# A change to a kernel

A Trainium2 kernel in raw Bass. Each change is traced through the code before it is run; then its result is given, and at the end why.

## The inputs

From the reference program:

~~~python
D_MODEL = 1024
BATCH = 1
SEQ = 512
DEPTH = 2
HEAD_DIM = 64
N_MIXERS = 4
MIX_W = D_MODEL // N_MIXERS
HEADS_PER_MIXER = MIX_W // HEAD_DIM
N_MIX_HEADS = N_MIXERS * HEADS_PER_MIXER
N_IN_PIECES = 11
IN_COLS = N_IN_PIECES * MIX_W
BLOCK = 128
SGU_CHUNK = 128
DILATED_PATTERNS = ((128, 1), (512, 4), (2048, 16))
CONV_WIDTH = 3
PEER_HEADS = 8
PEER_N_KEYS = 128
PEER_N_EXPERTS = PEER_N_KEYS * PEER_N_KEYS
PEER_HALF = 128
PEER_QUERY_DIM = 2 * PEER_HALF
PEER_TOPK = 16
PEER_TOKEN_CHUNK = 128
RMS_EPS = 1e-6
NEG = -1e30
kernel_name = "hybrid_sgu_dilated_conv_stickbreak_peer"
_drawn_inputs = setup_inputs
def setup_inputs(seed: int = 0) -> dict:
    key = jax.random.key(seed)
    ks = jax.random.split(key, 20)
    f32 = jnp.float32
    nrm = lambda k, shape, s: jax.random.normal(k, shape, f32) * s
    gain = lambda k, shape: 1.0 + 0.02 * jax.random.normal(k, shape, f32)
    return {
        "x": jax.random.normal(ks[0], (BATCH, SEQ, D_MODEL), f32),
        "g_mix_norm": gain(ks[1], (DEPTH, D_MODEL)),
        "w_in": nrm(ks[2], (DEPTH, D_MODEL, IN_COLS), D_MODEL ** -0.5),
        "w_sgu": nrm(ks[3], (DEPTH, HEADS_PER_MIXER, SGU_CHUNK, SGU_CHUNK), SGU_CHUNK ** -0.5),
        "b_sgu": gain(ks[4], (DEPTH, HEADS_PER_MIXER, SGU_CHUNK)),
        "g_sgu_v": gain(ks[5], (DEPTH, MIX_W)),
        "g_q_dil": gain(ks[6], (DEPTH, HEAD_DIM)),
        "g_k_dil": gain(ks[7], (DEPTH, HEAD_DIM)),
        "conv_w": nrm(ks[8], (DEPTH, CONV_WIDTH, MIX_W), CONV_WIDTH ** -0.5),
        "g_q_sb": gain(ks[9], (DEPTH, HEAD_DIM)),
        "g_k_sb": gain(ks[10], (DEPTH, HEAD_DIM)),
        "g_head_out": gain(ks[11], (DEPTH, D_MODEL)),
        "w_out": nrm(ks[12], (DEPTH, D_MODEL, D_MODEL), D_MODEL ** -0.5),
        "g_ffn_norm": gain(ks[13], (DEPTH, D_MODEL)),
        "w_peer_q": nrm(ks[14], (DEPTH, D_MODEL, PEER_HEADS * PEER_QUERY_DIM), D_MODEL ** -0.5),
        "peer_sub_keys": nrm(ks[15], (DEPTH, PEER_HEADS, 2, PEER_N_KEYS, PEER_HALF), PEER_HALF ** -0.5),
        "peer_u": nrm(ks[16], (DEPTH, PEER_N_EXPERTS, D_MODEL), D_MODEL ** -0.5),
        "peer_v": nrm(ks[17], (DEPTH, PEER_N_EXPERTS, D_MODEL), PEER_HEADS ** -0.5),
    }
def setup_inputs(seed=0):
    import zlib
    import numpy as np
    out = dict(_drawn_inputs(seed))
    spreads = {}
    factors = {'b_sgu': 4.161,
     'g_sgu_v': 3.565,
     'g_q_dil': 2.987,
     'g_k_dil': 2.895,
     'g_q_sb': 3.794,
     'g_k_sb': 3.767}
    for name, (base, spread) in spreads.items():
        noise = np.random.default_rng([zlib.crc32(name.encode()), seed]).standard_normal(out[name].shape)
        drawn = base * np.exp(spread * noise) if base else spread * noise
        out[name] = __import__('jax').numpy.asarray(drawn.astype(out[name].dtype))
    for name, factor in factors.items():
        out[name] = (out[name] * factor).astype(out[name].dtype)
    return out
~~~

## The kernel

This version passes the check below. Parts that the changes do not touch are left out, as marked.

~~~python
from contextlib import ExitStack
import numpy as np
import concourse.bass as bass
from concourse import mybir
F32 = mybir.dt.float32
U32 = mybir.dt.uint32
I32 = mybir.dt.int32
ALU = mybir.AluOpType
ACT = mybir.ActivationFunctionType
AX = mybir.AxisListType
P = 128
D = 1024
SEQ = 512
DEPTH = 2
NC = SEQ // P
STEPS = DEPTH * NC
KD = D // P
H, HD = 4, 64
MW = H * HD
PW = 256
N_IN, N_OUT, N_Q = 11, D // PW, 8
PH, TOPK = 8, 16
SLOTS = PH * TOPK
HEADS = STEPS * PH
EPS = 1e-6
NEG = -1e30
FAR = 1e33
SLOPES = [2.0 ** (-8.0 * (h + 1) / H) for h in range(H)]
LOWEST = -3.0e38
ROOT_MAGIC = 0x5F3759DF
# ... lines 31 to 114 stand in the diff
TOP_NO = {(s, h): n for (_, s, h), n in numbers("dve", "top pairs").items()}
QUERY_NO = {(s, h): n for (_, s, h), n in numbers("act", "queries").items()}
NORM_NO = {(part, s): n for (part, s, _), n in numbers("dve", "norm1", "qk", "sgu in", "cat", "norm2").items()}
NORMED_NO = {(part, s): n for (part, s, _), n in numbers("dve", "norm1", "cat", "norm2").items()}
PSO_NO = {key: n for n, key in enumerate(
    k for k in numbers("pe", "dil out", "sgu", "sums", "stick out") if k[0] != "dil out" or k[2] == 0)}
PSS_LIST = list(numbers("pe", "scores", "logits", "key scores"))
HN_LIST = [(part, s) for part, s, _ in numbers("dve", "norm1", "qk", "sgu in", "cat", "norm2")]
BATCH_NO, _batches = {}, 0
# ... lines 124 to 137 stand in the diff
    return sum(V_NO[K, k][0] == by for K in range(J) for k in range(TOPK))
C_ID, C_TRI, C_ONE, C_DELTA = 0, P, 2 * P, 3 * P
C_MULT = C_DELTA + SEQ
C_STRICT = C_MULT + SEQ
# ... lines 142 to 145 left out
def constants():
    c = np.zeros((P, C_WIDTH), np.float32)
    row, col = np.arange(P)[:, None], np.arange(P)[None, :]
# ... lines 149 to 152 left out
    mult = ((delta >= 0) & (delta <= 128)).astype(np.float32) + ((delta >= 0) & (delta % 4 == 0)) \
        + ((delta >= 0) & (delta % 16 == 0))
    c[:, C_DELTA:C_DELTA + SEQ] = np.where(mult > 0, delta, FAR)
    c[:, C_MULT:C_MULT + SEQ] = mult
    c[:, C_STRICT:C_STRICT + P] = row < col
    c[:, C_NEG:C_NEG + P] = np.where(row < col, 0.0, NEG)
# ... lines 159 to 173 stand in the diff
    plan = gather_plan()
    at = {g: q for q, g in enumerate(plan)}
    with ExitStack() as ctx:
        def sb(name, shape, dt=F32):
# ... lines 178 to 183 left out
        ring = sb("ring", [P, NB, D])
# ... lines 185 to 192 left out
        hn = sb("hn", [P, D])
        hT = sb("hT", [P, KD, 2 * P])
        htok = sb("htok", [P, NS, D])
# ... lines 196 to 205 left out
        cat = sb("cat", [P, 4, MW])
# ... lines 207 to 218 left out
        stick = tmq[:].rearrange("p j a (b w) -> p (j a b w)", w=MW).rearrange("p (c w) -> p c w", w=SEQ)
# ... lines 220 to 228 left out
        si = sb("si", [P, 2, TOPK], U32)
        top = sb("top", [P, TOPK])
# ... lines 231 to 233 left out
        gate = sb("gate", [P, NS, SLOTS])
        gsum = sb("gsum", [P, 1])
        rsum = sb("rsum", [P, 1])
        adot = sb("adot", [P, 2, TOPK])
        gl = sb("gl", [P, TOPK])
        wgt = sb("wgt", [P, 2, TOPK])
        diag = sb("diag", [P, ND, P])
        psY = ps("psY", [P, D])
        psP = ps("psP", [P, 2, 512])
        psT = ps("psT", [P, 2, 512])
        psS = ps("psS", [P, 512])
        psO = ps("psO", [P, 512])
        ident = cst[:, C_ID:C_ID + P]
# ... lines 247 to 249 left out
        s_par = sem("params_loaded")
# ... lines 251 to 290 left out
        cat_squared = sem("cat_squared")
        dotted = sem("dotted")
        a_gelu = sem("a_gelu")
        w_ready = sem("w_ready")
        diag_ready = sem("diag_ready")
        v_used = sem("v_used")
        vx_used = sem("vx_used")
        x_done = sem("x_done")
# ... lines 299 to 373 left out
        N_PAR, N_LATE = 9 * 16, 16
# ... lines 375 to 394 left out
        def landed(eng, g):
            q = at[g]
            eng.wait_ge(g_landed[q % NB], 16 * (q // NB + 1))
        @block.scalar
        def _(act):
# ... lines 400 to 427 left out
            def front(s, part, i):
# ... lines 429 to 530 left out
                elif part == "queries":
# ... lines 532 to 539 left out
                    nc.scalar.activation(qT[:, Q % 2, :, :n * P], psP[:, G % 2, :n * PW].rearrange("p (b t) -> p b t", b=2),
                                         ACT.Copy).then_inc(psp_act, 1)
                elif part == "key scores":
                    T = TOP_NO[s, i]
                    if T >= 2:
                        act.wait_ge(idx_ready, T - 1)
                    act.wait_ge(s_scores, T + 1)
                    if i == 0:
                        act.wait_ge(sum_ready, uses_before(GROUP_OF[s][-1] + 1))
                    nc.scalar.activation(sc[:, T % 2].rearrange("p a b -> p (a b)"), psS[:, :2 * P],
                                         ACT.Copy).then_inc(s_taken, 1)
                elif part == "gate exp":
                    T = TOP_NO[s, i]
                    act.wait_ge(idx_ready, T + 1)
                    if T:
# ... lines 555 to 580 stand in the diff
                if b >= 2:
                    pe.wait_ge(tp_taken, b - 1)
                for i, src in enumerate(srcs):
                    last = nc.tensor.transpose(psT[:, b % 2, i * P:(i + 1) * P], src, ident)
                last.then_inc(tp_ready, 1)
            def project(s, i, half):
                G, n = PIECE_NO[s, i], len(GROUP_OF[s])
                w, there, value, _ = piece_at(G)
# ... lines 589 to 593 left out
                if CB <= i < N_IN or i >= N_IN + N_OUT:
                    for k in range(KD):
                        last = nc.tensor.matmul(bank[:, half * n * P:(half + 1) * n * P], w[:, k, half * P:(half + 1) * P],
                                                hT[:, k, :n * P], start=(k == 0), stop=(k == KD - 1))
                elif half < n:
                    for k in range(KD):
                        last = nc.tensor.matmul(bank[:, half * PW:(half + 1) * PW], hT[:, k, half * P:(half + 1) * P], w[:, k],
# ... lines 601 to 629 left out
            def front(s, part, i):
# ... lines 631 to 665 left out
                elif part == "sums":
# ... lines 667 to 670 left out
                    if i:
                        last = nc.tensor.matmul(psO[:], cst[:, C_ONE:C_ONE + P], later[:], start=False, stop=True)
                    last.then_inc(sum_ready, 1)
                elif part == "stick out":
                    pe.wait_ge(sticked, uses_before(s + 1))
                    pso_wait("stick out", s, 0)
                    for h in range(H):
                        for j in range(c + 1):
                            last = nc.tensor.matmul(psO[:, h * HD:(h + 1) * HD], stick[:, j, h * P:(h + 1) * P],
                                                    vs[:, j, h * HD:(h + 1) * HD], start=(j == 0), stop=(j == c))
                    last.then_inc(sb_out, 1)
                elif part == "sgu":
                    pe.wait_ge(sgu_in, s + 1)
                    pso_wait("sgu", s, 0)
                    for h in range(H):
                        last = nc.tensor.matmul(psO[:, h * HD:(h + 1) * HD], sgw[:, h], tms[:, j, 1, h * HD:(h + 1) * HD],
                                                start=True, stop=True)
                    last.then_inc(sgu_out, 1)
# ... lines 689 to 691 left out
                elif part == "key scores":
                    a = GROUP_OF[s][0]
                    pe.wait_ge(sub_in, 16 * (GROUP_LIST.index(GROUP_OF[s]) + 1))
                    pe.wait_ge(*psp_freed(PIECE_NO[a, N_IN + N_OUT + i]))
                    wait_for(pe, pss_free("key scores", s, i))
                    for b in range(2):
                        last = nc.tensor.matmul(psS[:, b * P:(b + 1) * P], qT[:, QUERY_NO[a, i] % 2, b, j * P:(j + 1) * P],
# ... lines 699 to 724 stand in the diff
            made = [0]
            def link(ins):
                after(mark(ins))
            def mark(ins):
# ... lines 729 to 744 left out
            def top16(lists):
                first = [mark(v.max(values[:, 0:8], src)) for src, values, _, _ in lists]
                rest = []
# ... lines 748 to 751 left out
                last = []
# ... lines 753 to 759 left out
            found = [0]
            def across_heads(o):
                return cst[:, o:o + P].unsqueeze(1).broadcast_to([P, H, P])
            def front(s, part, i):
                l, c = divmod(s, NC)
                j = GROUP_OF[s].index(s)
                n = NORM_NO.get((part, s), 0) + 1
                if part == "norm1":
                    if c == 0:
                        dve.wait_ge(s_par, N_PAR * (l + 1))
                    root(n, 1, D)
                    v.tensor_scalar(hn[:], x[:, c], rs[:, 0:1], None, ALU.mult).then_inc(normed, 1)
                elif part == "qk":
                    dve.wait_ge(qk_squared, s + 1)
                    v.tensor_reduce(ss[:], sq[:].rearrange("p (h d) -> p h d", d=HD), AX.X, ALU.add).then_inc(sumsq, 1)
                    root(n, 16, HD)
                    hv = hn[:].rearrange("p (h d) -> p h d", d=HD)
# ... lines 777 to 780 left out
                    v.tensor_scalar(q, q, HD ** -0.5, None, ALU.mult).then_inc(qk_done, 1)
# ... lines 782 to 829 left out
                elif part == "exponent":
# ... lines 831 to 833 left out
                    v.tensor_tensor(z, z, psO[:], ALU.subtract).then_inc(pso_free, 1)
                    dve.wait_ge(pso_free, PSO_NO["sums", s, i] + 1)
                    if i == 0:
                        link(v.tensor_scalar(z, z, 0.0, None, ALU.min))
                        z4 = z.rearrange("p (h q) -> p h q", q=P)
                        v.tensor_tensor(z4, z4, across_heads(C_NEG), ALU.add).then_inc(lesser, 1)
                    else:
# ... lines 841 to 846 stand in the diff
                        dve.wait_ge(s_late, N_LATE * (l + 1))
                        mark(v.tensor_tensor(sgw[:], sgw[:], across_heads(C_TRIL), ALU.mult))
                    dve.wait_ge(v_squared, s + 1)
                    v.tensor_reduce(ss[:, :H], sq[:, :MW].rearrange("p (h d) -> p h d", d=HD), AX.X, ALU.add).then_inc(sumsq, 1)
                    root(n, H, HD)
                    vv = tms[:, j, 1].rearrange("p (h d) -> p h d", d=HD)
                    link(v.tensor_tensor(vv, vv, per_head(rs, H), ALU.mult))
# ... lines 854 to 859 stand in the diff
                                                      in1=tms[:, j, 0, o], op0=ALU.add, op1=ALU.mult)
                    last.then_inc(pso_free, 1)
                elif part == "conv":
                    dve.wait_ge(*psp_freed(PIECE_NO[GROUP_OF[s][0], N_IN - 1]))
# ... lines 864 to 868 left out
                    if s:
                        dve.wait_ge(tp_ready, BATCH_NO["conv", s - 1, 0] + 1)
# ... lines 871 to 883 left out
                elif part == "out":
                    G, n = PIECE_NO[s, N_IN + i], len(GROUP_OF[s])
                    dve.wait_ge(piece_ready, G + 1)
                    xs = x[:, c:c + n, i * PW:(i + 1) * PW]
# ... lines 888 to 927 left out
                elif part == "gate":
# ... lines 929 to 931 left out
                    v.tensor_scalar(g, g, rsum[:], None, ALU.mult).then_inc(gate_ready, 1)
                if part == "stick out":
                    dve.wait_ge(tp_taken, BATCH_NO["conv", s, 0] + 1)
                    dve.wait_ge(pso_free, PSO_NO["stick out", s, 0] + 1)
                    dve.sem_inc(cat_sq, 1)
                if part == "out" and i == N_OUT - 1:
                    dve.wait_ge(psp_dve, psp_freed(PIECE_NO[s, N_IN + i])[1])
                    dve.sem_inc(x_mixed, len(GROUP_OF[s]))
            def add_peer(s):
                dve.wait_ge(v_used, v_rows(PH * (s + 1), 0))
# ... lines 942 to 978 stand in the diff
    from concourse.bass_utils import run_bass_kernel_spmd
    def pieces(w):
        w = np.asarray(w)
        return w.reshape(DEPTH, KD, P, -1, PW).transpose(0, 3, 2, 1, 4)
# ... lines 983 to 1002 left out
    for name, a in ins.items():
        a = np.ascontiguousarray(a)
        arrays["in_" + name] = a
        args.append(nc.dram_tensor("in_" + name, a.shape, mybir.dt.from_np(a.dtype), kind="ExternalInput").ap())
    args.append(nc.dram_tensor("out", (SEQ, D), F32, kind="ExternalOutput").ap())
# ... lines 1008 to 1010 left out
~~~

## The check

Each version is built for the chip and then run in the instruction-level simulator with its race detector on. The run must end, and the outputs must be finite and agree with the reference within bounds. A version can fail by a data race, a semaphore race, a deadlock, NaN or inf, wrong values, a read of memory that it has not written, or a refusal by the build. The simulator fills memory that was never written with NaN and refuses most reads of bytes that still belong to an earlier tile.

## Change 1, to the kernel above

~~~diff
--- before.py
+++ after.py
@@ -31,84 +31,426 @@
 NEWTON = 3
 IN_ORDER = [2, 3, 8, 9, 4, 10, 0, 1, 5, 6, 7]
 DV, BV, SU, SV, CB = 4, 5, 6, 7, 8
-NB = 20
+NB = 19
 W_EARLY = N_IN + N_OUT
 NW = 2
-ND = 4
+ND = 12
 NS = 3
-GROUPS = [((0,), -72, 1.0, 1.0), ((1,), 22, 1.0, 0.95), ((2, 3), 126, 0.7, 1.2), ((4, 5), 336, 1.15, 1.3),
-          ((6, 7), 594, 0.97, 1.5)]
+def gather_plan():
+    plan = []
+    for J in range(HEADS + 1):
+        for k in range(TOPK):
+            if J < HEADS:
+                plan.append(("u", J, k))
+            if J >= 1:
+                plan.append(("v", J - 1, k))
+    return plan
+GROUPS = [((0,), -72, 1.0, 1.0), ((1,), 2, 0.95, 0.95), ((2, 3), 126, 0.9, 1.15), ((4, 5), 340, 1.2, 1.25),
+          ((6, 7), 600, 1.1, 1.5)]
 GROUP_LIST = [steps for steps, *_ in GROUPS]
 GROUP_OF = {s: steps for steps, *_ in GROUPS for s in steps}
-def mixer_parts(s, at):
-    end = 20 + 6 * (s % NC + 1)
-    p = [("act", at + t, part, 0) for t, part in
-         ((14.5, "v squares"), (19, "conv taken"), (end + 2, "cat squares"), (end + 5, "catT"))]
-    p += [("pe", at + t, part, 0) for t, part in ((18, "conv"), (21, "sgu"), (end, "stick out"), (end + 4, "catT"))]
-    p += [("dve", at + t, part, 0) for t, part in
-          ((16.5, "sgu in"), (15, "conv"), (19.5, "dil out"), (22, "sgu"), (end + 1, "stick out"), (end + 3, "cat"))]
-    for h in range(H):
-        o = at + 4 * h
-        p += [("pe", o, "scores", h), ("dve", o + 1, "bias", h), ("act", o + 2, "dil exp", h),
-              ("dve", o + 3, "weigh", h), ("pe", o + 4, "dil T", h), ("act", o + 5, "dil taken", h),
-              ("pe", o + 6, "dil out", h)]
-    for i in range(s % NC + 1):
-        o = at + 20 + 6 * i
-        p += [("pe", o, "logits", i), ("act", o + 1, "logits", i), ("dve", o + 2, "softplus", i),
-              ("pe", o + 3, "sums", i), ("dve", o + 4, "exponent", i), ("act", o + 5, "stick exp", i)]
-    return p, at + end
-def top_parts(at):
-    return [("pe", at, "key scores"), ("act", at + 0.5, "key scores"), ("dve", at + 1, "top keys"),
-            ("dve", at + 2, "top pairs"), ("dve", at + 2.75, "top index"), ("act", at + 3.5, "gate exp"),
-            ("dve", at + 4.5, "gate")]
-def front_parts(steps):
+SLOT_US, ROW_US = 2.65, 1.33
+U_SLACK, V_SLACK, X_SLACK = 5.0, 5.0, 9.0
+MARGIN = 1.0
+def front_times(steps):
     p, a, n = [], steps[0], len(steps)
-    def add(parts, s):
-        p.extend((eng, t, part, s, i) for eng, t, part, i in parts)
     for j, s in enumerate(steps):
         o = 4 * j
-        add([("act", o, "norm1", 0), ("dve", o + 1, "norm1", 0), ("pe", o + 2, "hT1", 0), ("act", o + 3, "hT1", 0)], s)
-    start = 4 * n
+        p += [(o, "act", "norm1", s, 0), (o + 1, "dve", "norm1", s, 0), (o + 2, "pe", "hT1", s, 0), (o + 3, "act", "hT1", s, 0)]
     for i in range(N_IN):
-        o = start + 2 * n * i
-        add([("pe", o, "piece", i), ("pe", o + n / 2, "rest of piece", i), ("act", o + 1.25 * n, "piece", i)], a)
+        o = 4 * n + 2 * n * i
+        p += [(o, "pe", "piece", a, i), (o + n / 2, "pe", "rest of piece", a, i), (o + 1.5 * n, "act", "piece", a, i)]
     for j, s in enumerate(steps):
-        o = start + 8 * n + 6 * j
-        add([("act", o, "qk squares", 0), ("dve", o + 1, "qk", 0), ("pe", o + 3, "qk", 0), ("act", o + 4, "qk taken", 0)], s)
+        o = 12 * n + 6 * j
+        p += [(o, "act", "qk squares", s, 0), (o + 1, "dve", "qk", s, 0), (o + 3, "pe", "qk", s, 0), (o + 4, "act", "qk taken", s, 0)]
     out = 18 if n == 1 else 50
     for s in steps:
-        parts, out = mixer_parts(s, out)
-        add(parts, s)
+        for h in range(H):
+            o = out + 4 * h
+            p += [(o, "pe", "scores", s, h), (o + 1, "dve", "bias", s, h), (o + 2, "act", "dil exp", s, h),
+                  (o + 3, "dve", "weigh", s, h), (o + 4, "pe", "dil T", s, h), (o + 5, "act", "dil taken", s, h),
+                  (o + 6, "pe", "dil out", s, h)]
+        p += [(out + 14.5, "act", "v squares", s, 0), (out + 15, "dve", "conv", s, 0), (out + 16.5, "dve", "sgu in", s, 0),
+              (out + 18, "pe", "conv", s, 0), (out + 19, "act", "conv taken", s, 0), (out + 19.5, "dve", "dil out", s, 0),
+              (out + 21, "pe", "sgu", s, 0), (out + 22, "dve", "sgu", s, 0)]
+        for i in range(s % NC + 1):
+            o = out + 20 + 6 * i
+            p += [(o, "pe", "logits", s, i), (o + 1, "act", "logits", s, i), (o + 2, "dve", "softplus", s, i),
+                  (o + 3, "pe", "sums", s, i), (o + 4, "dve", "exponent", s, i), (o + 5, "act", "stick exp", s, i)]
+        out += 20 + 6 * (s % NC + 1)
+        p += [(out, "pe", "stick out", s, 0), (out + 1, "dve", "stick out", s, 0), (out + 2, "act", "cat squares", s, 0),
+              (out + 3, "dve", "cat", s, 0), (out + 4, "pe", "catT", s, 0), (out + 5, "act", "catT", s, 0)]
     out += 6
     gap = 1.5 if n == 1 else 2 * n
     for i in range(N_OUT):
         o = out + gap * i
-        add([("pe", o, "piece", N_IN + i), ("pe", o + n / 2, "rest of piece", N_IN + i), ("dve", o + 1.25 * n, "out", i)], a)
+        p += [(o, "pe", "piece", a, N_IN + i), (o + n / 2, "pe", "rest of piece", a, N_IN + i), (o + 1.5 * n, "dve", "out", a, i)]
     second = out + N_OUT * gap - 1
     for j, s in enumerate(steps):
         o = second + 4 * j
-        add([("act", o, "norm2", 0), ("dve", o + 1, "norm2", 0), ("pe", o + 2, "hT2", 0), ("act", o + 3, "hT2", 0)], s)
+        p += [(o, "act", "norm2", s, 0), (o + 1, "dve", "norm2", s, 0), (o + 2, "pe", "hT2", s, 0), (o + 3, "act", "hT2", s, 0)]
     top = second + 4 * n
     for h in range(PH):
         o = top + (5 * n - n // 2) * h
-        add([("pe", o, "piece", N_IN + N_OUT + h), ("pe", o + n / 2, "rest of piece", N_IN + N_OUT + h),
-             ("act", o + 1.25 * n, "queries", h)], a)
+        p += [(o, "pe", "piece", a, N_IN + N_OUT + h), (o + n / 2, "pe", "rest of piece", a, N_IN + N_OUT + h),
+              (o + 1.25 * n, "act", "queries", a, h)]
         for j, s in enumerate(steps):
-            p.extend((eng, t, part, s, h) for eng, t, part in top_parts(o + 1.25 * n + 1 + 4 * j))
+            o1 = o + 1.25 * n + 1 + 4 * j
+            p += [(o1, "pe", "key scores", s, h), (o1 + 0.5, "act", "key scores", s, h), (o1 + 1, "dve", "top keys", s, h),
+                  (o1 + 2, "dve", "top pairs", s, h), (o1 + 2.75, "dve", "top index", s, h), (o1 + 3.5, "act", "gate exp", s, h),
+                  (o1 + 4.5, "dve", "gate", s, h)]
     return p, top
-def part_tables():
-    tables = {"act": [], "pe": [], "dve": []}
+def cost(eng, part, s, i):
+    n, w = len(GROUP_OF[s]), s % NC + 1
+    if part in ("piece", "rest of piece"):
+        if eng == "act":
+            return 0.3 * n
+        whole = CB <= i < N_IN or i >= N_IN + N_OUT
+        return 3.5 * n / 2 if whole or n == 2 else 3.5 if part == "piece" else 0.0
+    return {"pe": {"hT1": 1.1, "qk": 1.1, "catT": 1.1, "hT2": 1.1, "scores": 0.25 * w, "dil T": 0.15 * w, "dil out": 0.15 * w,
+                   "conv": 0.3, "sgu": 0.5, "logits": 1.2, "sums": 0.9 if i == 0 else 1.75, "stick out": 0.5 * w,
+                   "key scores": 0.5},
+            "act": {"norm1": 1.2, "norm2": 1.2, "hT1": 2.4, "catT": 2.4, "hT2": 1.1, "qk squares": 1.1, "qk taken": 1.3,
+                    "v squares": 0.4, "dil exp": 0.3 + 0.1 * w, "dil taken": 0.2 + 0.1 * w, "logits": 3.6, "stick exp": 0.7,
+                    "conv taken": 0.4, "cat squares": 1.1, "queries": 0.6, "key scores": 0.4, "gate exp": 1.7},
+            "dve": {"norm1": 2.9, "qk": 6.6, "bias": 0.3 + 0.3 * w, "weigh": 0.2 + 0.15 * w, "dil out": 0.6, "softplus": 1.3,
+                    "exponent": 1.2, "stick out": 0.4, "sgu in": 3.2, "sgu": 0.7, "conv": 2.6, "cat": 4.6, "out": 0.35 * n,
+                    "norm2": 4.4, "top keys": 3.0, "top pairs": 2.8, "top index": 2.9, "gate": 0.5}}[eng][part]
+def needs(eng, part, s, i):
+    S, a, n, c, l = GROUP_OF[s], GROUP_OF[s][0], len(GROUP_OF[s]), s % NC, s // NC
+    last, g = S[-1], GROUP_LIST.index(S)
+    d = []
+    before = GROUP_LIST[g - 1] if g else None
+    first_q = N_IN + N_OUT
+    heads = [(t, h) for h in range(PH) for t in S]
+    one_back, two_back = [(heads[heads.index((s, i)) - b] if (s, i) in heads and heads.index((s, i)) >= b else None) for b in (1, 2)]
+    if (eng, part) == ("act", "norm1"):
+        if l:
+            d += [("dve", "x", s - NC, 0)]
+        if before:
+            d += [("act", "hT2", before[-1], 0)]
+    elif part == "hT1":
+        d += [("dve", "norm1", s, 0)] if eng == "pe" else [("pe", "hT1", s, 0)]
+        if before:
+            d += [("pe", "rest of piece", before[0], first_q + PH - 1)]
+            if a == NC:
+                d += [("dve", "top index", before[-1], PH - 1)]
+    elif (eng, part) == ("dve", "norm1"):
+        d += [("act", "norm1", s, 0)]
+    elif (eng, part) == ("pe", "piece"):
+        taken = "hT1" if i < N_IN else "catT" if i < first_q else "hT2"
+        d += [("act", taken, t, 0) for t in S] + [("load", a, i)]
+    elif (eng, part) == ("pe", "rest of piece"):
+        d += [("pe", "piece", s, i)]
+    elif (eng, part) == ("act", "piece"):
+        d += [("pe", "rest of piece", s, i)]
+        if before and i == 0:
+            d += [("dve", "top index", before[-1], PH - 1)]
+    elif part == "qk squares":
+        d += [("act", "piece", a, 3)]
+    elif part == "qk":
+        d += [("act", "qk squares", s, 0)] if eng == "dve" else [("dve", "qk", s, 0)]
+    elif part == "qk taken":
+        d += [("pe", "qk", s, 0)]
+    elif part == "scores":
+        d += [("act", "qk taken", s, 0)]
+        if s:
+            d += [("act", "stick exp", s - 1, (s - 1) % NC)]
+    elif part == "bias":
+        d += [("pe", "scores", s, i)]
+        if i >= 2:
+            d += [("pe", "dil T", s, i - 2)]
+        elif s:
+            d += [("act", "stick exp", s - 1, (s - 1) % NC), ("dve", "dil out", s - 1, 0)]
+    elif part == "dil exp":
+        d += [("dve", "bias", s, i)]
+    elif part == "weigh":
+        d += [("act", "dil exp", s, i)]
+    elif part == "dil T":
+        d += [("dve", "weigh", s, i)]
+    elif part == "dil taken":
+        d += [("pe", "dil T", s, i)]
+        if i >= 2:
+            d += [("pe", "dil out", s, i - 2)]
+    elif (eng, part) == ("pe", "dil out"):
+        d += [("act", "dil taken", s, i), ("act", "piece", a, DV)]
+    elif (eng, part) == ("dve", "dil out"):
+        d += [("pe", "dil out", s, H - 1), ("dve", "weigh", s, H - 1)]
+        if s:
+            d += [("dve", "cat" if s != a else "norm2", s - 1, 0)]
+    elif part == "v squares":
+        d += [("act", "piece", a, SV)]
+    elif part == "sgu in":
+        d += [("act", "v squares", s, 0)]
+    elif part == "sgu":
+        d += [("dve", "sgu in", s, 0)] if eng == "pe" else [("pe", "sgu", s, 0)]
+        if s:
+            d += [("dve", "cat" if s != a else "norm2", s - 1, 0)]
+    elif part == "conv":
+        d += [("act", "piece", a, N_IN - 1)] if eng == "dve" else [("dve", "conv", s, 0)]
+        if s:
+            d += [("pe", "conv", s - 1, 0) if eng == "dve" else ("dve", "cat" if s != a else "norm2", s - 1, 0)]
+    elif part == "conv taken":
+        d += [("pe", "conv", s, 0)]
+        if s:
+            d += [("dve", "cat" if s != a else "norm2", s - 1, 0)]
+    elif part == "logits":
+        d += [("act", "qk taken", s, 0), ("pe", "dil out", s, H - 1)] if eng == "pe" else [("pe", "logits", s, i), ("pe", "dil out", s, H - 1),
+                                                            ("act", "piece", a, BV), ("dve", "weigh", s, H - 1)]
+        if eng == "act" and i >= 2:
+            d += [("act", "stick exp", s, i - 2), ("dve", "softplus", s, i - 1), ("pe", "sums", s, i - 2)]
+    elif part == "softplus":
+        d += [("act", "logits", s, i)]
+        if i:
+            d += [("pe", "sums", s, i - 1)]
+    elif part == "sums":
+        d += [("dve", "softplus", s, i)]
+    elif part == "exponent":
+        d += [("pe", "sums", s, i)]
+    elif part == "stick exp":
+        d += [("dve", "exponent", s, i), ("dve", "qk", last, 0)]
+    elif (eng, part) == ("pe", "stick out"):
+        d += [("act", "stick exp", s, c)]
+    elif (eng, part) == ("dve", "stick out"):
+        d += [("pe", "stick out", s, 0), ("act", "conv taken", s, 0), ("dve", "sgu", s, 0), ("dve", "dil out", s, 0)]
+    elif part == "cat squares":
+        d += [("dve", "stick out", s, 0)]
+    elif part == "cat":
+        d += [("act", "cat squares", s, 0)]
+    elif part == "catT":
+        d += [("dve", "cat", s, 0)] if eng == "pe" else [("pe", "catT", s, 0), ("pe", "rest of piece", a, N_IN - 1)]
+    elif part == "out":
+        d += [("pe", "rest of piece", s, N_IN + i)]
+    elif part == "norm2":
+        d += [("dve", "out", a, N_OUT - 1)] if eng == "act" else [("act", "norm2", s, 0)]
+        if eng == "dve" and s >= NS:
+            d += [("u", PH * (s - NS + 1) - 1, TOPK - 1)]
+    elif part == "hT2":
+        d += [("dve", "norm2", s, 0)] if eng == "pe" else [("pe", "hT2", s, 0), ("pe", "rest of piece", a, first_q - 1)]
+    elif part == "queries":
+        d += [("pe", "rest of piece", s, first_q + i)]
+        if i >= 2:
+            d += [("pe", "key scores", last, i - 2)]
+    elif part == "key scores":
+        d += [("act", "queries", a, i)] if eng == "pe" else [("pe", "key scores", s, i)]
+        if eng == "act" and two_back:
+            d += [("dve", "top index", *two_back)]
+    elif part == "top keys":
+        d += [("act", "key scores", s, i)]
+        if one_back:
+            d += [("dve", "top index", *one_back)]
+    elif part == "top pairs":
+        d += [("dve", "top keys", s, i)]
+        if i == 0 and s >= NS:
+            d += [("dve", "x", s - NS, 0)]
+    elif part == "top index":
+        d += [("dve", "top pairs", s, i)]
+    elif part == "gate exp":
+        d += [("dve", "top index", s, i)]
+        if one_back:
+            d += [("dve", "gate", *one_back)]
+    elif part == "gate":
+        d += [("act", "gate exp", s, i)]
+    return d
+HELD = {("pe", "scores"): "psS", ("pe", "logits"): "psS", ("pe", "key scores"): "psS",
+        ("pe", "sgu"): "psO", ("pe", "sums"): "psO", ("pe", "stick out"): "psO", ("pe", "piece"): "psP",
+        ("act", "norm1"): "hn", ("act", "qk squares"): "hn", ("act", "v squares"): "hn", ("act", "cat squares"): "hn",
+        ("act", "norm2"): "hn"}
+FREED = {("dve", "bias"): "psS", ("act", "logits"): "psS", ("act", "key scores"): "psS",
+         ("dve", "dil out"): "psO", ("dve", "sgu"): "psO", ("dve", "exponent"): "psO", ("dve", "stick out"): "psO",
+         ("act", "piece"): "psP", ("dve", "out"): "psP", ("act", "queries"): "psP",
+         ("pe", "hT1"): "hn", ("pe", "qk"): "hn", ("dve", "sgu in"): "hn", ("pe", "catT"): "hn", ("pe", "hT2"): "hn"}
+BATCHES = {("pe", "hT1"): 2, ("pe", "qk"): 2, ("pe", "dil T"): 1, ("pe", "conv"): 1, ("pe", "catT"): 2, ("pe", "hT2"): 2}
+TAKEN_BY = {"hT1": "hT1", "qk": "qk taken", "dil T": "dil taken", "conv": "conv taken", "catT": "catT", "hT2": "hT2"}
+TAKES = {("act", "hT1"): 2, ("act", "qk taken"): 2, ("act", "dil taken"): 1, ("act", "conv taken"): 1, ("act", "catT"): 2,
+         ("act", "hT2"): 2}
+def plan_orders():
+    due, classes, follows, missing, ready = {}, {}, {}, {}, {}
     for steps, start, rate, top_rate in GROUPS:
-        parts, top = front_parts(steps)
-        for eng, t, part, s, i in parts:
-            tables[eng].append((start + rate * min(t, top) + top_rate * max(t - top, 0), part, s, i))
-    return {eng: sorted(rows, key=lambda row: row[0]) for eng, rows in tables.items()}
-PARTS = part_tables()
-FIRST_SLOT = int(min(row[0] for rows in PARTS.values() for row in rows)) - 1
-def at_slot(eng, slot):
-    return [row[1:] for row in PARTS[eng] if slot <= row[0] < slot + 1]
+        parts, top = front_times(steps)
+        for t, eng, part, s, i in parts:
+            due[eng, part, s, i] = 150 + SLOT_US * (start + rate * min(t, top) + top_rate * max(t - top, 0))
+            classes.setdefault((eng, part), []).append((eng, part, s, i))
+    for key in due:
+        missing[key] = set(needs(*key))
+        for d in missing[key]:
+            follows.setdefault(d, []).append(key)
+    for cls in classes:
+        classes[cls].sort(key=lambda key: (GROUP_OF[key[2]], due[key]))
+    loads = sorted((key[2:] for key in due if key[:2] == ("pe", "piece")), key=lambda si: (si[0], due["pe", "piece", si[0], si[1]]))
+    load_no = {si: n for n, si in enumerate(loads)}
+    orders = {"pe": [], "act": [], "dve": []}
+    left = {"psS": 1, "psO": 1, "psP": 2, "hn": 1}
+    batches, untaken = 2, []
+    busy = {eng: None for eng in orders}
+    done, events, now = {}, [], 0.0
+    plan = gather_plan()
+    place = {g: q for q, g in enumerate(plan)}
+    consumed = {}
+    state = dict(gather=0, pool=0.0, dma=0.0, load=0, u=0, w=0, gelu=0, v=0, x=0, sp=0.0)
+    landed, pe_rows, by, vdone = {}, [], {}, [0] * (STEPS + 1)
+    diags = dict(made=0, used=0)
+    def at(t, kind, key):
+        events.append((t, kind, key))
+    def finish(key):
+        done[key] = now
+        for nxt in follows.get(key, ()):
+            missing[nxt].discard(key)
+            if not missing[nxt]:
+                t = now + (MARGIN if nxt[0] != key[0] else 0.0)
+                ready[nxt] = max(ready.get(nxt, 0.0), t)
+                at(ready[nxt], "wake", None)
+    for key in due:
+        if not missing[key]:
+            ready[key] = 0.0
+    def queue_loads():
+        while state["load"] < len(loads):
+            n = state["load"]
+            used = n - NB // 2 if n < W_EARLY else n - NW if n >= W_EARLY + NW else -1
+            s, i = loads[n]
+            if used >= 0 and ("pe", "rest of piece", *loads[used]) not in done:
+                return
+            if (s, i) == (NC, 0) and ("dve", "top index", NC - 1, PH - 1) not in done:
+                return
+            state["dma"] = max(state["dma"], now + 2.0) + 2.5
+            at(state["dma"], "end", ("load", s, i))
+            state["load"] += 1
+    def queue_gathers():
+        while state["gather"] < len(plan):
+            q = state["gather"]
+            kind, J, k = plan[q]
+            if kind == "u" and k == 0 and ("dve", "top index", J // PH, J % PH) not in done:
+                return
+            if q == 0 and ("pe", "rest of piece", *loads[W_EARLY - 1]) not in done:
+                return
+            if q >= NB and plan[q - NB] not in done:
+                return
+            t = max(state["pool"], now + 0.3)
+            state["pool"] = t + 1.25
+            state["dma"] = max(state["dma"], t + 2.6) + 1.25
+            at(state["dma"] + 0.3, "land", plan[q])
+            state["gather"] += 1
+    def choices(eng):
+        c = []
+        for (e, part), keys in classes.items():
+            if e != eng or not keys:
+                continue
+            key = keys[0]
+            if missing[key] or ready[key] > now + 1e-9:
+                continue
+            if (eng, part) in HELD and not left[HELD[eng, part]]:
+                continue
+            if part == "dil out" and eng == "pe" and key[3] == 0 and not left["psO"]:
+                continue
+            if (eng, part) in BATCHES and batches < BATCHES[eng, part]:
+                continue
+            if (eng, part) in TAKES and (not untaken or untaken[0] != key[1:]):
+                continue
+            c.append((due[key], key))
+        if eng == "dve":
+            if state["u"] < len(plan):
+                J, k = divmod(state["u"], TOPK)
+                if J < HEADS and ("u", J, k) in landed and (J < 2 or ("gelu", J - 2) in done):
+                    c.append((landed["u", J, k] + U_SLACK, ("u", J, k)))
+            J = state["w"]
+            if J < HEADS and ("gelu", J) in done and ("dve", "gate", J // PH, J % PH) in done and state["v"] >= TOPK * (J - 1):
+                c.append((0.0, ("w", J)))
+            s = state["x"]
+            if s < STEPS and vdone[s] == SLOTS:
+                c.append((0.0, ("dve", "x", s, 0)))
+        if state["v"] < HEADS * TOPK:
+            J, k = divmod(state["v"], TOPK)
+            if J < state["w"] and ("w", J) in done:
+                if eng == "dve" and ("v", J, k) in landed:
+                    c.append((landed["v", J, k] + X_SLACK, ("v", J, k)))
+                if eng == "act" and diags["made"] - diags["used"] < ND and ("v", J, k) in landed:
+                    c.append((done["w", J], ("d", J, k)))
+        if eng == "act":
+            J = state["gelu"]
+            if J < HEADS and ("u", J, TOPK - 1) in done and (J == 0 or ("w", J - 1) in done):
+                c.append((0.0, ("gelu", J)))
+        if eng == "pe" and pe_rows and ("d", *pe_rows[0]) in done and ("v", *pe_rows[0]) in landed \
+                and pe_rows[0][0] // PH <= state["x"]:
+            c.append((landed[("v", *pe_rows[0])] + V_SLACK, ("v", *pe_rows[0])))
+        return c
+    def begin(eng, key):
+        nonlocal batches
+        orders[eng].append(key)
+        if key[0] == "u":
+            state["u"] += 1
+            us = 1.2
+        elif key[0] == "w":
+            us = 0.2
+        elif key[0] == "gelu":
+            state["gelu"] += 1
+            us = 1.6
+        elif key[0] == "d":
+            us = 0.3
+            state["v"] += 1
+            by[key[1:]] = 0
+            pe_rows.append(key[1:])
+            diags["made"] += 1
+        elif key[0] == "v":
+            us = 1.75
+            if eng == "dve":
+                us = 1.25
+                state["v"] += 1
+                by[key[1:]] = 1
+            else:
+                pe_rows.pop(0)
+        elif key[1] == "x":
+            us = 1.2
+        else:
+            us = cost(*key)
+            classes[key[:2]].pop(0)
+            if key[:2] in HELD:
+                left[HELD[key[:2]]] -= 1
+            if key[:2] == ("pe", "dil out") and key[3] == 0:
+                left["psO"] -= 1
+            if key[:2] in BATCHES:
+                batches -= BATCHES[key[:2]]
+                untaken.append((TAKEN_BY[key[1]], *key[2:]))
+        busy[eng] = key
+        at(now + us, "end", (eng, key))
+    at(0.0, "wake", None)
+    while events:
+        now = min(event[0] for event in events)
+        due_now, events[:] = ([event for event in events if event[0] <= now + 1e-9],
+                              [event for event in events if event[0] > now + 1e-9])
+        for _, kind, key in due_now:
+            if kind == "land":
+                landed[key] = now
+            elif kind == "end" and key[0] == "load":
+                finish(key)
+            elif kind == "end":
+                eng, key = key
+                busy[eng] = None
+                if key[0] == "v":
+                    vdone[key[1] // PH] += 1
+                    if eng == "pe":
+                        diags["used"] += 1
+                elif key[0] == "w":
+                    state["w"] += 1
+                elif key[0] not in ("u", "gelu", "d") and key[1] == "x":
+                    state["x"] += 1
+                elif key[:2] in FREED:
+                    left[FREED[key[:2]]] += 1
+                if key[:2] in TAKES:
+                    batches += TAKES[key[:2]]
+                    untaken.pop(0)
+                finish(key)
+        queue_loads()
+        queue_gathers()
+        for eng in orders:
+            if busy[eng] is None:
+                c = choices(eng)
+                if c:
+                    begin(eng, min(c)[1])
+    assert not any(classes.values()) and state["x"] == STEPS
+    return orders, by
+ORDERS, ROW_BY = plan_orders()
 def numbers(eng, *names):
-    rows = [row[1:] for row in PARTS[eng] if row[1] in names]
+    rows = [key[1:] for key in ORDERS[eng] if key[0] == eng and key[1] in names]
     return {row: n for n, row in enumerate(rows)}
 PIECE_NO = {(s, i): n for (_, s, i), n in numbers("pe", "piece").items()}
 PIECE_LIST = list(PIECE_NO)
@@ -124,14 +466,10 @@
 for _part, _s, _i in numbers("pe", "hT1", "qk", "dil T", "conv", "catT", "hT2"):
     BATCH_NO[_part, _s, _i] = _batches
     _batches += 1 if _part in ("dil T", "conv") else 2
-def vector_rows(J):
-    return BUSY_ROWS.get(J, (3, 7, 11, 15))
-BUSY_ROWS = {J: (1, 3, 5, 7, 9, 11, 13, 15) for J in range(8, 15)}
-BUSY_ROWS.update({J: (7, 15) for lo, hi in ((5, 7), (15, 20), (30, 36), (46, 53)) for J in range(lo, hi)})
 V_NO, _counts = {}, [0, 0]
 for _J in range(HEADS):
     for _k in range(TOPK):
-        _by = int(_k in vector_rows(_J))
+        _by = ROW_BY[_J, _k]
         V_NO[_J, _k] = _by, _counts[_by]
         _counts[_by] += 1
 def v_rows(J, by):
@@ -159,15 +497,6 @@
     c[:, C_TRIL:C_TRIL + P] = row <= col
     c[:, C_IOTA:C_IOTA + TOPK] = np.arange(TOPK)
     return c
-def gather_plan():
-    plan = []
-    for J in range(HEADS + 1):
-        for k in range(TOPK):
-            if J < HEADS:
-                plan.append(("u", J, k))
-            if J >= 1:
-                plan.append(("v", J - 1, k))
-    return plan
 def trunk(nc, x_in, cst_in, w_in, w_out, w_q, subkeys, w_sgu, b_sgu, conv_w, g_mix, g_head, g_ffn,
           g_sgu, g_qd, g_kd, g_qs, g_ks, *rest):
     tables_u, tables_v, out = rest[:DEPTH], rest[DEPTH:2 * DEPTH], rest[2 * DEPTH]
@@ -555,26 +884,24 @@
                         act.wait_ge(gate_ready, T)
                     g = gate[:, s % NS, i * TOPK:(i + 1) * TOPK]
                     nc.scalar.activation(g, g, ACT.Exp, accum_out=gsum[:]).then_inc(top_exp, 1)
-            for slot in range(FIRST_SLOT, 0):
-                for part, s, i in at_slot("act", slot):
-                    front(s, part, i)
-            for J in range(HEADS + 1):
-                for k in range(TOPK):
-                    by, m = V_NO.get((J - 1, k), (1, 0))
-                    if by == 0:
-                        act.wait_ge(w_ready, J)
-                        if m >= ND:
-                            act.wait_ge(v_used, m - ND + 1)
-                        nc.scalar.activation(diag[:, m % ND], ident, ACT.Copy,
-                                             scale=wgt[:, (J - 1) % 2, k:k + 1]).then_inc(diag_ready, 1)
-                    for part, s, i in at_slot("act", J * TOPK + k):
-                        front(s, part, i)
-                if J < HEADS:
+            for name, *where in ORDERS["act"]:
+                if name == "d":
+                    J, k = where
+                    m = V_NO[J, k][1]
+                    act.wait_ge(w_ready, J + 1)
+                    if m >= ND:
+                        act.wait_ge(v_used, m - ND + 1)
+                    nc.scalar.activation(diag[:, m % ND], ident, ACT.Copy,
+                                         scale=wgt[:, J % 2, k:k + 1]).then_inc(diag_ready, 1)
+                elif name == "gelu":
+                    J = where[0]
                     act.wait_ge(dotted, TOPK * (J + 1))
                     if J:
                         act.wait_ge(w_ready, J)
-                    nc.scalar.activation(gl[:], adot[:, J % 2],
-                                         ACT.Gelu_apprx_tanh).then_inc(a_gelu, 1)
+                    nc.scalar.activation(gl[:], adot[:, J % 2], ACT.Gelu_apprx_tanh).then_inc(a_gelu, 1)
+                else:
+                    part, s, i = where
+                    front(s, part, i)
         @block.tensor
         def _(pe):
             def transposes(b, srcs):
@@ -699,26 +1026,23 @@
                                                 sub[:, 2 * i + b], start=True, stop=True)
                     last.then_inc(s_scores, 1)
             pe.wait_ge(s_cst, 16)
-            for slot in range(FIRST_SLOT, 0):
-                for part, s, i in at_slot("pe", slot):
+            for name, *where in ORDERS["pe"]:
+                if name == "v":
+                    J, k = where
+                    m, s = V_NO[J, k][1], J // PH
+                    first, final = m == v_rows(PH * s, 0), m == v_rows(PH * (s + 1), 0) - 1
+                    landed(pe, ("v", J, k))
+                    pe.wait_ge(diag_ready, m + 1)
+                    if first and s:
+                        pe.wait_ge(x_done, s)
+                    r = ring[:, at["v", J, k] % NB]
+                    for b in range(2):
+                        last = nc.tensor.matmul(psY[:, b * 512:(b + 1) * 512], diag[:, m % ND],
+                                                r[:, b * 512:(b + 1) * 512], start=first, stop=final)
+                    last.then_inc(v_used, 1)
+                else:
+                    part, s, i = where
                     front(s, part, i)
-            for J in range(HEADS + 1):
-                for k in range(TOPK):
-                    by, m = V_NO.get((J - 1, k), (1, 0))
-                    if by == 0:
-                        s, h = divmod(J - 1, PH)
-                        first, final = m == v_rows(PH * s, 0), m == v_rows(PH * (s + 1), 0) - 1
-                        landed(pe, ("v", J - 1, k))
-                        pe.wait_ge(diag_ready, m + 1)
-                        if first and s:
-                            pe.wait_ge(x_done, s)
-                        r = ring[:, at[("v", J - 1, k)] % NB]
-                        for b in range(2):
-                            last = nc.tensor.matmul(psY[:, b * 512:(b + 1) * 512], diag[:, m % ND],
-                                                    r[:, b * 512:(b + 1) * 512], start=first, stop=final)
-                        last.then_inc(v_used, 1)
-                    for part, s, i in at_slot("pe", J * TOPK + k):
-                        front(s, part, i)
         @block.vector
         def _(dve):
             v = nc.vector
@@ -841,6 +1165,8 @@
                         v.tensor_scalar(z, z, 0.0, None, ALU.min).then_inc(lesser, 1)
                 elif part == "stick out":
                     dve.wait_ge(sb_out, s + 1)
+                    if s:
+                        dve.wait_ge(cat_squared, s)
                     v.tensor_copy(cat[:, 3], psO[:, :MW]).then_inc(pso_free, 1)
                 elif part == "sgu in":
                     if c == 0:
@@ -854,6 +1180,8 @@
                     v.tensor_tensor(tms[:, j, 1], tms[:, j, 1], gsv[:], ALU.mult).then_inc(sgu_in, 1)
                 elif part == "sgu":
                     dve.wait_ge(sgu_out, s + 1)
+                    if s:
+                        dve.wait_ge(cat_squared, s)
                     for h in range(H):
                         o = slice(h * HD, (h + 1) * HD)
                         last = v.scalar_tensor_tensor(out=cat[:, 0, o], in0=psO[:, o], scalar=sgb[:, h:h + 1],
@@ -942,37 +1270,38 @@
                 dve.wait_ge(vx_used, v_rows(PH * (s + 1), 1))
                 v.tensor_tensor(x[:, s % NC], x[:, s % NC], psY[:], ALU.add).then_inc(x_done, 1)
             dve.wait_ge(s_cst, 16)
-            for slot in range(FIRST_SLOT, 0):
-                for part, s, i in at_slot("dve", slot):
-                    front(s, part, i)
-            for J in range(HEADS + 1):
-                s, h = divmod(J, PH)
-                for k in range(TOPK):
-                    if J < HEADS:
-                        landed(dve, ("u", J, k))
-                        r = ring[:, at[("u", J, k)] % NB]
-                        v.tensor_tensor_reduce(out=r, in0=r, in1=htok[:, s % NS], scale=1.0, scalar=0.0,
-                                               op0=ALU.mult, op1=ALU.add, accum_out=adot[:, J % 2, k:k + 1]).then_inc(dotted, 1)
-                    by, m = V_NO.get((J - 1, k), (0, 0))
-                    if by:
-                        xs = x[:, (J - 1) // PH % NC]
-                        landed(dve, ("v", J - 1, k))
-                        dve.wait_ge(w_ready, J)
-                        if m:
-                            dve.wait_ge(vx_used, m)
-                        v.scalar_tensor_tensor(out=xs, in0=ring[:, at[("v", J - 1, k)] % NB],
-                                               scalar=wgt[:, (J - 1) % 2, k:k + 1], in1=xs,
-                                               op0=ALU.mult, op1=ALU.add).then_inc(vx_used, 1)
-                    for part, s1, i in at_slot("dve", J * TOPK + k):
-                        front(s1, part, i)
-                if J < HEADS:
+            for name, *where in ORDERS["dve"]:
+                if name == "u":
+                    J, k = where
+                    if k == 0 and J >= 2:
+                        dve.wait_ge(a_gelu, J - 1)
+                    landed(dve, ("u", J, k))
+                    r = ring[:, at["u", J, k] % NB]
+                    v.tensor_tensor_reduce(out=r, in0=r, in1=htok[:, J // PH % NS], scale=1.0, scalar=0.0, op0=ALU.mult,
+                                           op1=ALU.add, accum_out=adot[:, J % 2, k:k + 1]).then_inc(dotted, 1)
+                elif name == "v":
+                    J, k = where
+                    m = V_NO[J, k][1]
+                    xs = x[:, J // PH % NC]
+                    landed(dve, ("v", J, k))
+                    dve.wait_ge(w_ready, J + 1)
+                    if m:
+                        dve.wait_ge(vx_used, m)
+                    v.scalar_tensor_tensor(out=xs, in0=ring[:, at["v", J, k] % NB], scalar=wgt[:, J % 2, k:k + 1],
+                                           in1=xs, op0=ALU.mult, op1=ALU.add).then_inc(vx_used, 1)
+                elif name == "w":
+                    J = where[0]
+                    s, h = divmod(J, PH)
                     dve.wait_ge(gate_ready, TOP_NO[s, h] + 1)
                     dve.wait_ge(a_gelu, J + 1)
                     if J >= 2:
                         dve.wait_ge(diag_ready, v_rows(J - 1, 0))
                     v.tensor_tensor(wgt[:, J % 2], gl[:], gate[:, s % NS, h * TOPK:(h + 1) * TOPK], ALU.mult).then_inc(w_ready, 1)
-                if J >= PH and J % PH == 0:
-                    add_peer(J // PH - 1)
+                elif where[0] == "x":
+                    add_peer(where[1])
+                else:
+                    part, s, i = where
+                    front(s, part, i)
 def kernel(x, g_mix_norm, w_in, w_sgu, b_sgu, g_sgu_v, g_q_dil, g_k_dil, conv_w, g_q_sb, g_k_sb, g_head_out,
            w_out, g_ffn_norm, w_peer_q, peer_sub_keys, peer_u, peer_v):
     import concourse.bacc as bacc
~~~

### Trace

**Step 1. Hunks in order.**
- Constants and tables: `NB` 20→19, `ND` 4→12. `gather_plan` moves up, before `GROUPS`. `part_tables`/`at_slot` give way to `plan_orders`, which yields `ORDERS` and `ROW_BY`; `numbers` now reads `ORDERS`.
- Row split: `vector_rows` is removed and `V_NO` takes `_by` from `ROW_BY`.
- The old `gather_plan` is deleted from its old place before `trunk`.
- ACT loop: walks `ORDERS["act"]` with "d", "gelu" and front parts; touches `diag`, `wgt`, `gl`, `adot`, `w_ready`, `v_used`, `diag_ready`.
- PE loop: "v" rows and front parts; touches `psY`, `diag`, `ring`, `x_done`.
- DVE parts: "stick out" and "sgu" gain `dve.wait_ge(cat_squared, s)` before writing `cat`.
- DVE loop: "u", "v", "w", "x" and front parts; "u" gains a wait on `a_gelu`.

**Step 2. Space.** One `ring` slot is D fp32 = 4096 bytes per partition, so 19 slots save 4096. `diag` grows by 8 × 128 × 4 = 4096 bytes. The total is unchanged, so no limit can be crossed.

**Step 3. Does the plan run as Python?** Front keys are `("pe","piece",s,i)`, so `name` is the engine and `part, s, i = where` unpacks three. The DVE key `("dve","x",s,0)` reaches `elif where[0] == "x"`. `numbers` filters on `key[0] == eng`, which keeps `("v",J,k)` out. In `min(c)`, ties on time compare tuples whose first differing fields have the same type. A zero cost ("rest of piece", n = 1, moving halves) puts an end event at `now`, handled on the next pass. `trunk` keeps its own `at` dictionary; the `at` function is local to `plan_orders`. The removed names `at_slot`, `PARTS`, `vector_rows` appear in no printed surviving line.

**Step 4. Can the orders deadlock?** An order recorded from a run stays executable if every kernel wait was already true when the run began that instruction. Each wait is compared with `needs` and `choices`.
- "u", J = 2: `a_gelu >= 1`. The planner asks `("gelu", 0) in done`. J = 63: `a_gelu >= 62`, planner asks gelu 61.
- "gelu" J: `dotted >= 16(J+1)` against `("u", J, 15) in done`, and `w_ready >= J` against `("w", J-1) in done`.
- "d": `w_ready >= J+1` against `("w", J) in done`; `v_used >= m-11` for m ≥ 12 against `made - used < 12`. At m = 12 with one row used, made − used = 11, allowed, and the wait needs `v_used >= 1`. They agree.
- "w": `diag_ready >= v_rows(J-1, 0)`. The planner needs `state["v"] >= 16(J-1)`, counting diagonals begun rather than finished. Those are already earlier in ACT's list, with their own needs met, so this only stalls briefly.
- PE first row of step s: `x_done >= s` against `pe_rows[0][0] // PH <= state["x"]`.
- "x": `v_used`, `vx_used` totals against `vdone[s] == SLOTS`.

**Step 5. Front resources.** `psS`, `psO` and `hn` are single units in `left`, so take and free alternate, and `PSO_NO`/`PSS_LIST` numbering from the PE order matches the freeing order. "dil out" takes `psO` at head 0 and releases it at DVE "dil out". For `psP` there are two units, but banks are fixed by `G % 2`; could piece G+1 be freed before G and let G+2 start in the plan? "out" pieces follow all input pieces through catT, and "queries" follow all "out" through norm2 and hT2. The next group's first ACT piece follows "top index" of the last head. Within one kind, class lists keep order. So frees are in order.

PSUM transposes: `transposes` waits `tp_taken >= b-1`, while the planner demands two free batches for the double ones, which is stricter. ACT takes in `untaken` order, matching `BATCH_NO`.

**Step 6. A gap in `needs`.** "gate exp" waits `gate_ready >= T`, while `one_back` looks only inside a group. For the first head of a new group the previous group's last "gate" is not demanded. It would matter only if that gate were still unissued after the whole next group's mixers. Its due time is a few slots after its head, and DVE picks the smallest due, so it is issued far earlier. No cycle appears.

**Step 7. `adot`, `gl`, `wgt`.** `adot[:, J % 2]` is rewritten by "u" J after `a_gelu >= J-1`, that is gelu J−2 has read it. `gl` is rewritten after `w_ready >= J`, that is "w" J−1 has read it. `wgt[:, J % 2]` for J = 2: ACT's readers of head 0 are covered by `diag_ready >= v_rows(1, 0)`, and DVE's own rows of head 0 precede it in the list. This is a write after reads, and list order alone is no wait. DVE's "v" waits `w_ready >= J+1` even on its own engine, which answers the VectorE page's warning on read-after-write. Consecutive "v" rows on x wait `vx_used >= m`.

**Step 8. `psY` and `diag`.** `state["v"]` advances one row at a time, so ACT diagonals, PE rows and DVE rows each stay in (J, k) order and m rises by one. `start=first` falls on the step's first PE row and `stop` on its last; each matmul `b` fills its own 512-column bank. PE waits `landed` and `diag_ready >= m+1`. DVE's read of `psY` waits the last `v_used`; the next start waits `x_done`. Bank conflict is closed.

**Step 9. `ring` with 19 slots.** For "v" and "u", `landed` waits `16 * (q // 19 + 1)` on `g_landed[q % 19]`: q = 0 → 16, q = 19 on slot 0 → 32, and q = 2047 is slot 14 at 1728. The gather's release waits stand in left-out lines; they can use `V_NO`, whose printed counts follow the new split. Early weights take two slots each, `NB // 2` = 9 in the planner; the indexing itself is left out.

**Step 10. `cat`.** Could "sgu" of s+1 overwrite `cat[:, 0]` while ACT squares step s? The new wait, `cat_squared >= s+1` for "sgu" of s+1, covers that, and DVE's own "cat" read precedes by `needs`. "stick out" has the same wait. ACT's "conv taken" against DVE's "cat" read, and DVE "dil out", are planned in order, but their semaphore lines are left out.

**Step 11. `gate` and `htok`.** Step s reuses slot s % 3. "top pairs" at i = 0 follows "x" of s−3, and norm2 follows the last "u" of s−3.

**Step 12. Weighing.** No printed line fails. The remaining doubt is in left-out waits that once relied on the old order between parts. The riskiest new access is the early refill of `adot` by "u", closed by `dve.wait_ge(a_gelu, J - 1)`; next is `cat`, closed by the `cat_squared` waits. The forecast is that it passes; if not, a race in an unprinted front part is the likeliest fault.

Verdict before the run: it passes the check (chance of passing: 72 in 100).

### Result

The version deadlocked.

~~~text
DeadlockException: Deadlock detected!
simulate(): machine quiescent with 13 timeline(s) still parked — deadlock:
  Core 0: ACT waits for DVE, DVE waits for SP, SP waits for PE, PE waits for ACT.
  Core 0: ACT is stuck at I-9879 (EventSemaphore, just before kernel.py:886): idx_ready (Sem169) is 16 and must be >= 17. DVE I-22373 (TensorScalarPtr, kernel.py:1254) would add 1, but comes 46 instructions after I-22298, where DVE is stuck; 47 more instructions would add to it.
  Core 0: DVE is stuck at I-22298 (EventSemaphore, just before kernel.py:1061): params_loaded (Sem105) is 144 and must be >= 288. SP I-207 (DMACopy, kernel.py:668) would add 16, but comes 4 instructions after I-199, where SP is stuck; 8 more instructions would add to it.
  Core 0: SP is stuck at I-199 (DMACopy, kernel.py:696): piece_ready (Sem139) is 63 and must be >= 64. PE I-15427 (Matmult, kernel.py:923) would add 1, but comes 27 instructions after I-15395, where PE is stuck; 51 more instructions would add to it.
  Core 0: PE is stuck at I-15395 (Matmult, kernel.py:1040): diag_ready (Sem177) is 202 and must be >= 203. ACT I-9883 (Activation, kernel.py:894) would add 1, but comes 4 instructions after I-9879, where ACT is stuck; 710 more instructions would add to it.
  Core 0: PL is stuck at I-2300 (RegisterMove, just before kernel.py:721): dotted (Sem174) is 245 and must be >= 246. DVE I-27917 (ISA, kernel.py:1280) would add 1, but comes 14 instructions after I-22298, where DVE is stuck; 778 more instructions would a
~~~

## Trying a fix

DVE's `params_loaded` is 144 and must be >= 288, `N_PAR * (l + 1)` at `norm1` of step 4. SP, whose parameter copy comes 4 instructions on, waits for `piece_ready` 64, piece 63: query piece 2 of group (2, 3). PE stands before it on `diag_ready` 203; ACT owes that diagonal behind `gate exp` T = 16, which needs `idx_ready` 17, and that `top index` follows DVE's stuck `norm1`. PL's line is cut. `needs` gives DVE `norm1` only ACT's `norm1`; the layer edge stands at `hT1`, so `plan_orders` puts `norm1` too early. It must follow `("load", NC, 0)`, which `queue_loads` holds until the layer's last `top index` and an older query piece. Mending `needs` reorders the plan without weakening a wait. The first `gate exp` of a group lacks its edge to the previous group's last `gate`.

~~~diff
--- before.py
+++ after.py
@@ -138,4 +138,6 @@
     elif (eng, part) == ("dve", "norm1"):
         d += [("act", "norm1", s, 0)]
+        if s == NC:
+            d += [("load", NC, 0)]
     elif (eng, part) == ("pe", "piece"):
         taken = "hT1" if i < N_IN else "catT" if i < first_q else "hT2"
@@ -250,4 +252,6 @@
         if one_back:
             d += [("dve", "gate", *one_back)]
+        elif before:
+            d += [("dve", "gate", before[-1], PH - 1)]
     elif part == "gate":
         d += [("act", "gate exp", s, i)]
~~~

`norm1` of step 4 now enters DVE's list after every `top index` of layer 0, so SP can pass pieces 63 to 67 and likely issue the nine parameter copies. The new edges close no cycle: `hT1` of step 4 already waited for the last `top index`, and no layer 0 part needs `hn` by then. Space is unchanged. The risk is a wait on the late parameters or the sub-keys, or a race among unprinted parts of layer 1. Chance of passing: 76 in 100.

The patched version passed the check.

The run confirms that modelling DVE `norm1`'s wait in `needs` ends the deadlock; the patched version was not run on a chip. It is a cure: every wait stays. Given up is the early place of step 4's DVE `norm1`, which the message shows ahead of the first `top index` of steps 2 and 3. "It must follow `("load", NC, 0)`" is too strong: the kernel waits for parameters, and the load only stands in for them. The two edges were not tested apart; the message shows no engine stuck on `gate_ready`, so it gives no evidence that the `gate` edge was needed.

## Why change 1 failed

The rule comes from the code: an order recorded by `plan_orders` is known to be free of deadlock only if every kernel wait is modelled there or implied by what is modelled. The waits and in-order queues are real, so a chip would hang too; the Trainium skill's page "Debugging Trainium Hangs" names unsatisfiable waits as a usual cause.

The old slots protected the wait: the last "gate" of steps 2 and 3 came near 329, step 4's DVE "norm1" near 337.

The trace in hindsight. Step 4 failed. It states the right rule, "if every kernel wait was already true", and says "Each wait is compared", yet lists only row, gelu, weight, diagonal and x waits. The front parts' waits were left to their match with `needs`. Step 5 treats only their shared resources, and step 6 tests one front wait, "gate exp"; the gap it names there is real, and it was not the fault.

The printed `s_par` wait was never visited. `needs` lets ACT "norm1" of step 4 start once step 3's "hT2" and step 0's "x" are done, which can be before the queries of steps 2 and 3. `queue_loads` holding `(NC, 0)` until the last `top index` hinted that loads at the layer change come late. The SP order itself is known only through the message.

The arithmetic of steps 2 and 9 recounts correctly. Step 12 named a race as the likeliest fault, when an unmodelled wait points to a deadlock. Its "No printed line fails" was false, and the doubt did not lie only in left-out waits: the wait that closed the ring is printed.

To carry over. When a fixed instruction order is replaced by one simulated at build time, match every semaphore wait in the emitted parts, parameter loads included, with a dependency in the planner, or show that the modelled ones imply it; a wait with neither can close a ring through an in-order queue.
